# A change to a kernel

A Trainium2 kernel in raw Bass. Each change is traced through the code before it is run; then its result is given, and at the end why.

## The inputs

From the reference program:

~~~python
D_MODEL = 1024
BATCH = 1
SEQ = 256
DEPTH = 1
DEC_BATCH = 1
DEC_SEQ = 1024
PAST_LEN = 128
N_META = 16
D_MIX = D_MODEL
D_POOL = D_MIX // 4
POOL_WINDOWS = (2, 4, 8, 16)
N_POOL_GROUPS = len(POOL_WINDOWS)
D_POOL_GROUP = D_POOL // N_POOL_GROUPS
D_MLSTM = D_MIX - D_POOL
N_HEADS = 4
HEAD_DIM = D_MLSTM // N_HEADS
CHUNK = 64
CONV_K = 3
N_GATE = 4 * N_HEADS
N_IN = D_POOL + 4 * D_MLSTM + N_GATE
N_EXPERTS = 16
CAPACITY_FACTOR = 2
D_FF = D_MODEL
EPS = 1e-6
NEG = -1e30
kernel_name = "hybrid_pool_mlstm_ec_encoder"
_drawn_inputs = setup_inputs
def setup_inputs(seed: int = 0) -> dict:
    key = jax.random.key(seed)
    ks = jax.random.split(key, 20)
    f32 = jnp.float32
    nrm = lambda k, s, sc: jax.random.normal(k, s, f32) * sc
    gate_base = jnp.array([0.0, 0.0, 3.0, 3.0], f32)[None, :, None]
    return {
        "x_prompt": nrm(ks[0], (BATCH, SEQ, D_MODEL), 1.0),
        "x_sample": nrm(ks[1], (DEC_BATCH, DEC_SEQ, D_MODEL), 1.0),
        "meta_tokens": nrm(ks[2], (N_META, D_MODEL), 1.0),
        "norm1_g": 1.0 + nrm(ks[3], (DEPTH, D_MODEL), 0.02),
        "w_in": nrm(ks[4], (DEPTH, D_MODEL, N_IN), D_MODEL ** -0.5),
        "conv_w": nrm(ks[5], (DEPTH, CONV_K, 2 * D_MLSTM), CONV_K ** -0.5),
        "conv_b": nrm(ks[6], (DEPTH, 2 * D_MLSTM), 0.01),
        "gate_b": gate_base + nrm(ks[7], (DEPTH, 4, N_HEADS), 0.3),
        "pool_w": nrm(ks[8], (DEPTH, N_POOL_GROUPS, D_POOL_GROUP, D_POOL_GROUP), D_POOL_GROUP ** -0.5),
        "pool_scale": 1.0 + nrm(ks[9], (DEPTH, D_POOL), 0.02),
        "mh_norm_g": 1.0 + nrm(ks[10], (DEPTH, D_MLSTM), 0.02),
        "w_out": nrm(ks[11], (DEPTH, D_MIX, D_MODEL), D_MIX ** -0.5),
        "norm2_g": 1.0 + nrm(ks[12], (DEPTH, D_MODEL), 0.02),
        "w_router": nrm(ks[13], (DEPTH, D_MODEL, N_EXPERTS), D_MODEL ** -0.5),
        "w_gate": nrm(ks[14], (DEPTH, N_EXPERTS, D_MODEL, D_FF), D_MODEL ** -0.5),
        "w_up": nrm(ks[15], (DEPTH, N_EXPERTS, D_MODEL, D_FF), D_MODEL ** -0.5),
        "w_down": nrm(ks[16], (DEPTH, N_EXPERTS, D_FF, D_MODEL), D_FF ** -0.5),
        "final_g": 1.0 + nrm(ks[17], (D_MODEL,), 0.02),
    }
def setup_inputs(seed=0):
    import zlib
    import numpy as np
    out = dict(_drawn_inputs(seed))
    spreads = {}
    factors = {'norm1_g': 3.059,
     'conv_b': 37.131,
     'pool_scale': 4.212,
     'mh_norm_g': 11.78,
     'norm2_g': 3.659,
     'final_g': 8.214}
    for name, (base, spread) in spreads.items():
        noise = np.random.default_rng([zlib.crc32(name.encode()), seed]).standard_normal(out[name].shape)
        drawn = base * np.exp(spread * noise) if base else spread * noise
        out[name] = __import__('jax').numpy.asarray(drawn.astype(out[name].dtype))
    for name, factor in factors.items():
        out[name] = (out[name] * factor).astype(out[name].dtype)
    return out
~~~

## The kernel

This version passes the check below. Parts that the changes do not touch are left out, as marked.

~~~python
import math
import numpy as np
import concourse.bass as bass
from concourse import mybir
from concourse.alu_op_type import AluOpType as ALU
from contextlib import ExitStack
F32 = mybir.dt.float32
BF16 = mybir.dt.bfloat16
U32 = mybir.dt.uint32
ACT = mybir.ActivationFunctionType
AX = mybir.AxisListType
P = 128
# ... lines 13 to 18 left out
NT = -(-LEN // P)
# ... lines 20 to 28 left out
PAIR = 2 * HD
VW = HD + 1
NE = 16
Y_W = D_POOL + PAIR
CAP_P, CAP_S = 2 * 272 // NE, 2 * 1040 // NE
SLOTS = CAP_P + CAP_S
SB_ROWS = SLOTS - P
EPS = 1e-6
NEG = -1e30
LN_SCALE = math.log(HD ** -0.5)
ORDER_X = (1, 3, 0, 2) + tuple(range(4, NT))
# ... lines 40 to 45 stand in the diff
NR = BW + 4
KEPT = NT - 1
RING_F = 3
def layout():
    o, at = {}, 0
    for name, n in (("hT", KT * T), ("qT", 3 * T), ("kT", 3 * 1424), ("og", NT * PAIR), ("v", NT * 2 * VW + 2),
                    ("Cb", NT * 3 * VW + 1), ("W", 2 * KT * PAIR), ("q1h", 1424), ("Z", 1424), ("negM", T), ("scratch", 1888),
                    ("E", 512), ("Pm", 512), ("kw", 2 * PAIR), ("Cf", 3 * VW + 1), ("hh", 2 * PAIR), ("mhg", PAIR), ("pw", 2 * P), ("junk", HD)):
        o[name] = at
        at += n
    o["end"] = at
    return o
def bank_plan():
    keys = []
    for i in range(NT):
        keys += [("x", i, 0), ("x", i, 1)]
        keys += [("gt", i - 2)] if i > 1 else []
    keys += [("gt", NT - 2), ("gt", NT - 1), ("par",)]
    keys += [("u", j, c) for j in range(2) for c in range(3)]
    for p in range(2):
        for j in range(3):
            if p == 0 and j == 2:
                keys += [("rc", i) for i in range(NT)]
            keys += [("qk", p, 0, j, c) for c in range(3)]
        if p == 0:
            keys += [("po", j, g) for j in range(2) for g in range(3)]
        else:
            keys += [("vo", p, i, 1) for i in range(NT)]
        keys += [("qk", p, 1, j, c) for j in range(3) for c in range(3)]
        keys += [("vo", p, i, 0) for i in range(NT)]
        keys += [("kb", p, NT - 1)]
        for i in range(NT - 1, 0, -1):
            keys += [("kb", p, i - 1), ("cb0", p, i), ("cb1", p, i)]
# ... lines 79 to 102 stand in the diff
        self.eng, self.sem, self.n = eng, sem, 0
    def do(self, ins):
        ins.then_inc(self.sem, 1)
        self.n += 1
        return self.n
    def settle(self):
        self.eng.wait_ge(self.sem, self.n)
def encoder_program(nc, x_prompt, x_sample, meta, g1, w_in, conv_w, conv_b, gate_b, pool_w, pool_scale,
                    mh_g, w_out, g2, w_router, w_gate, w_up, w_down, final_g, rcount, y_all):
    plan, off = bank_plan(), layout()
    y_d = nc.dram_tensor("mixer_out", (T, Y_W), F32, kind="Internal").ap()
# ... lines 114 to 119 left out
    with ctx:
# ... lines 121 to 125 left out
        def area(name, n, parts=P, shift=0):
            a = off[name] + shift if isinstance(name, str) else name + shift
            return arena[0:parts, a:a + n]
        ident = sb("ident", [P, P])
# ... lines 130 to 138 left out
        banks = ctx.enter_context(nc.psum_tensor("bank", [P, 8, 512], F32))
        ps = [banks[:, b, :] for b in range(8)]
# ... lines 141 to 186 left out
        full = [sem(f"bank{b}_full") for b in range(8)]
        free = [sem(f"bank{b}_free") for b in range(8)]
# ... lines 189 to 199 left out
        act_step, dve_step, pool_step = sem("act_step"), sem("dve_step"), sem("pool_step")
# ... lines 201 to 212 left out
        own_full, own_free = [sem("own0_full"), sem("own1_full")], [sem("own0_free"), sem("own1_free")]
# ... lines 214 to 233 left out
        def multiplied(eng, key):
            b, k = plan[key]
            eng.wait_ge(full[b], k)
        def read_out(eng, key):
            b, k = plan[key]
# ... lines 239 to 255 left out
        yT_t, x2, t_t, tT_t = ([slab(2 * n + s) for s in range(2)] for n in range(4))
# ... lines 257 to 269 left out
        RANK_S = -(-CAP_S // 8) * 8
        RANKS = 2 * RANK_S
        JOINT_AT = (RANK_S - CAP_P) // 8
# ... lines 273 to 305 left out
        def load_y(sp, n):
            i = ORDER_B[n]
            if n >= 2:
                multiplied(sp, ("yT", n - 2, 1))
            sp.dma_start(y_t[n % 2], y_d[i * P:(i + 1) * P, :]).then_inc(y_in[n % 2], 16)
        def load_x3(sp, n):
            i = ORDER_B[n]
# ... lines 313 to 316 left out
        def x3_count(n):
            return 16 * sum(len(x_rows[ORDER_B[a]]) for a in range(n % 2, n + 1, 2))
# ... lines 319 to 345 left out
        with nc.Block() as block:
            @block.sync
            def _(sp):
# ... lines 349 to 362 left out
                def load_factors(m):
# ... lines 364 to 366 left out
                    for j, parts, h in ((0, slice(0, P), 0), (1, slice(0, 64), 0), (1, slice(64, P), 1), (2, slice(0, P), 1)):
                        src = fac_d[p, h::2, tile_cols(i)].unsqueeze(0).to_broadcast([parts.stop - parts.start, 2, P])
                        sp.dma_start(qf[n][parts, :, j, :], src).then_inc(fac_in[n], 16)
# ... lines 370 to 405 left out
                for n in range(3, len(w_blocks)):
# ... lines 407 to 417 left out
                    if n == 3:
# ... lines 419 to 424 left out
                        for p in range(2):
                            for j, parts, h in ((0, slice(0, P), 0), (1, slice(0, 64), 0), (1, slice(64, P), 1), (2, slice(0, P), 1)):
                                sp.dma_start(spc[parts, 6 * p + j:6 * p + 6:3, :],
                                             carry_d[:, 2 * p + h, :].unsqueeze(0).to_broadcast([parts.stop - parts.start, 2, NT])).then_inc(carry_in, 16)
# ... lines 429 to 461 left out
                for n in range(NT):
# ... lines 463 to 469 left out
                    if n == NT - BT - 1:
                        multiplied(sp, ("yT", n, 1))
                        load_expert(0)
                    i = ORDER_B[n]
# ... lines 474 to 477 left out
                for h in range(2):
                    read_out(sp, ("wo", NT - 1, h))
# ... lines 480 to 500 left out
            def _(pool):
                st = Steps(pool, pool_step)
                st.do(pool.memset(ident[:, :], 0.0))
                st.do(pool.memset(masks[:, :, :, :], 0.0))
                st.settle()
                pool.affine_select(out=ident[:, :], in_=ident[:, :], compare_op=ALU.not_equal, fill=1.0, base=0,
# ... lines 507 to 521 left out
                def shifted(out, a, lo, hi, d0, d1, parts=slice(0, P)):
                    st.do(pool.tensor_tensor(out[parts, lo:hi], a[parts, lo + d0:hi + d0], a[parts, lo + d1:hi + d1], ALU.add))
# ... lines 524 to 542 left out
                def normed_gate(n):
                    i = ORDER_B[n]
# ... lines 545 to 588 left out
                def add(n, h):
# ... lines 590 to 592 left out
                    read_out(pool, ("wo", n, h))
# ... lines 594 to 596 left out
                def weigh(n, h):
                    c = slice(512 * h, 512 * h + 512)
                    pool.wait_ge(x2_ready, 2 * n + h + 1)
                    if n + h == 0:
                        pool.wait_ge(g2_in, 16)
                    if n >= 2 and h == 0:
                        pool.wait_ge(t_out[n % 2], 16 * (n // 2))
                    st.do(pool.tensor_tensor(t_t[n % 2][:, c], x2[n % 2][:, c], g2b[:, c], ALU.mult))
                    st.settle()
                    pool.sem_inc(t_weighed, 1)
# ... lines 607 to 613 left out
                    st.do(pool.tensor_scalar(e, e, -1.0, 2.0, ALU.mult, ALU.add))
                    st.settle()
                    st.do(pool.tensor_tensor(r, r, e, ALU.mult))
                    st.settle()
                    pool.sem_inc(root_ready, 1)
                st.do(pool.memset(small[:, 92:93], -1.0))
                for n in range(NT):
                    m = n + HELD
                    if m < NT:
                        if ORDER_B[m] == EARLY:
                            pool.wait_ge(rs_ready, 3)
# ... lines 625 to 632 stand in the diff
                reciprocal_root(NT - 1)
                weigh(NT - 1, 1)
                multiplied(pool, ("wo", NT - 1, 1))
                for s in range(2):
                    pool.wait_ge(t_out[s], 16 * len(range(s, NT, 2)))
                for blk, n in BLKS:
                    pool.wait_ge(idx_ready, blk + 1)
                    pool.indirect_dma_start(out=xe[0:n, blk, :], out_offset=None, in_=t_d[:, :],
                                            in_offset=bass.IndirectOffsetOnAxis(ap=idxc[0:n, blk, 0:1], axis=0)).then_inc((xe_in, tail_in)[blk], 16)
                def gather(e, n_steps):
                    at = bass.ds(e, 1)
# ... lines 644 to 687 left out
            def _(act):
                st = Steps(act, act_step)
                def evac(key, out, src, func=ACT.Copy, **kw_):
                    b, k = plan[key]
                    act.wait_ge(full[b], k)
                    return act.activation(out, src(ps[b]), func, **kw_).then_inc(free[b], 1)
                def tail_out(key, out, func):
                    b, k = plan[key]
# ... lines 696 to 725 left out
                for i in range(NT):
# ... lines 727 to 731 left out
                    act.activation(small[:, 32 + i:33 + i], small[:, i:i + 1], ACT.Sqrt, scale=1.0 / D, bias=small[:, 94:95]).then_inc(sq_done, 1)
# ... lines 733 to 748 left out
                st.do(act.activation(R[2], R[2], ACT.Exp, scale=-1.0))
                st.settle()
                act.activation(R[2], R[2], ACT.Ln, bias=1.0).then_inc(rows_act, 1)
                for j in range(2):
                    for c, (lo, hi) in enumerate(CHUNKS):
                        b, k = plan[("u", j, c)]
# ... lines 755 to 766 left out
                def gate_rows(step):
# ... lines 768 to 770 left out
                    if step == 1:
                        rows_out(R[3], R[5], ACT.Exp, scale=-1.0)
                    if step == 2:
                        rows_out(negM, R[4], ACT.Copy, scale=-1.0)
# ... lines 775 to 779 left out
                def conv_centre(p, w, j):
# ... lines 781 to 785 left out
                    for c, (lo, hi) in enumerate(CHUNKS):
                        if n == 0:
                            gate_rows(c)
                        b, k = plan[("qk", p, w, j, c)]
# ... lines 790 to 795 left out
                    for n_seq, (lo, hi) in enumerate(REAL):
                        last = act.activation(qkT[w][:, j, lo:hi], Z[:, 1 + n_seq + lo:1 + n_seq + hi], ACT.Identity,
                                              scale=par[:, 12 + ct:13 + ct], bias=par[:, 36 + ct:37 + ct])
# ... lines 799 to 803 left out
                def weigh_keys(p, i, n):
                    b, k = plan[("kb", p, i)]
# ... lines 806 to 808 left out
                    if i:
                        for h in range(2):
                            r = row(1, 2 * p + h)
                            last = act.activation(kw[:, n % 2, h, :], ps[b][:, h * HD:(h + 1) * HD], ACT.Copy, scale=cols[:, i, 0, r:r + 1])
                    if i < KEPT:
# ... lines 814 to 817 left out
                        for h in range(2):
                            r = row(0, 2 * p + h)
                            last = act.activation(kept_keys[i][:, h * HD:(h + 1) * HD], ps[b][:, h * HD:(h + 1) * HD], ACT.Copy,
                                                  scale=cols[:, i, 0, r:r + 1])
# ... lines 822 to 846 left out
                for p in range(2):
# ... lines 848 to 872 left out
                    for i in range(NT):
                        b, k = plan[("vo", p, i, 0)]
                        if i == 0:
                            act.wait_ge(ones_set, 1)
                        if i == NT - 1:
                            tail_out(("vo", p, i, 0), v, ACT.Copy)
                            continue
# ... lines 880 to 894 left out
                def move(key, out, parts=P, w=512):
                    multiplied(act, key)
                    act.activation(out, ps[plan[key][0]][0:parts, 0:w], ACT.Copy).then_inc(free[plan[key][0]], 1)
                def halves(name, n, slots):
                    for h in range(2):
                        move((name, n, h), slots[n % 2][:, 512 * h:512 * h + 512])
                def exponentials(part):
                    lo, hi = PARTS[part]
                    act.wait_ge(soft_dve, part + 1)
                    act.activation(L[:, lo:hi, :], L[:, lo:hi, :], ACT.Exp).then_inc(soft_act, 1)
                def affinities(g):
                    lo, hi = AF_TILES[g]
                    src = ps[plan[("af", g)][0]]
                    if g == 0:
                        act.wait_ge(af_blank, 1)
                        multiplied(act, ("af", g))
                        act.activation(AF_two[32:TWO, LATE + lo * P:LATE + BOUND], src[0:NE, 0:BOUND - lo * P], ACT.Copy)
                    if g < 3:
                        move(("af", g), AF[:, lo * P:hi * P], NE, (hi - lo) * P)
                        return
                    multiplied(act, ("af", g))
                    b = plan[("af", g)][0]
                    act.activation(AF_two[32:TWO, LATE:LATE + hi * P], src[0:NE, 0:hi * P], ACT.Copy).then_inc(free[b], 1)
                def take_sum(n, h):
                    key = ("wo", n, h)
                    multiplied(act, key)
                    if h == 0 and n >= 2:
                        act.wait_ge(x2_out[n % 2], 16 * (n // 2))
                        act.wait_ge(t_ready, 2 * (n - 1))
                    b = plan[key][0]
                    if ORDER_B[n] == NT - 1:
                        w = 512 // QUARTERS
                        for g in range(QUARTERS):
                            c = slice(512 * h + g * w, 512 * h + (g + 1) * w)
                            last = act.activation(x2[n % 2][0:TAIL, c], ps[b][g * TAIL:(g + 1) * TAIL, 0:w], ACT.Copy)
                    else:
                        last = act.activation(x2[n % 2][:, 512 * h:512 * h + 512], ps[b][:, :], ACT.Copy)
                    if n + 1 < NT:
                        last.then_inc(free[b], 1)
                    else:
                        last.then_inc(x2_ready, 1)
                        act.wait_ge(x2_ready, 2 * n + h + 1)
                        act.sem_inc(free[b], 1)
                def square(n, h):
                    act.wait_ge(x2_ready, 2 * n + h + 1)
                    if n + h:
                        st.settle()
                    else:
                        act.wait_ge(y_raw, 2 * NT)
                    st.do(act.activation(junk_b[:, 0:512], x2[n % 2][:, 512 * h:512 * h + 512], ACT.Square, accum_out=small[:, 16 * h + n:16 * h + n + 1]))
                    st.settle()
                    if h == 0:
                        st.do(act.activation(small[:, 64 + n:65 + n], small[:, n:n + 1], ACT.Identity, scale=1.0 / D, bias=small[:, 94:95]))
                    else:
                        act.activation(small[:, 32 + n:33 + n], small[:, 16 + n:17 + n], ACT.Sqrt, scale=1.0 / D, bias=small[:, 64 + n:65 + n]).then_inc(x2_sq, 1)
                def scale(n):
                    act.wait_ge(root_ready, n + 1)
                    for h in range(2):
                        act.wait_ge(t_weighed, 2 * n + h + 1)
                        c = slice(512 * h, 512 * h + 512)
                        act.activation(t_t[n % 2][:, c], t_t[n % 2][:, c], ACT.Copy, scale=small[:, 48 + n:49 + n]).then_inc(t_ready, 1)
                def take_partial(n):
                    move(("lp", n), partial[n % 2], P, P)
                def take_logits(n):
                    multiplied(act, ("lg", n))
                    act.wait_ge(root_ready, n + 1)
                    b = plan[("lg", n)][0]
                    act.activation(L[:, ORDER_B[n], :], ps[b][:, 0:NE], ACT.Copy, scale=small[:, 48 + n:49 + n]).then_inc(free[b], 1)
# ... lines 963 to 999 stand in the diff
                take_sum(n, 1)
                square(n, 1)
                move(("tT", n, 1), tT_t[n % 2][:, 512:D])
                take_partial(n)
                take_logits(n)
                exponentials(2)
                scale(n)
                affinities(3)
                def silu_pair(e, fp):
                    act.wait_ge(gu_full, e * 4 + fp + 1)
                    act.wait_ge(hid_done, e * 4 + fp + 1)
# ... lines 1011 to 1020 left out
                def root_mean(i):
# ... lines 1022 to 1026 left out
                    act.activation(small[:, 16 + i:17 + i], small[:, i:i + 1], ACT.Sqrt, scale=1.0 / D, bias=small[:, 94:95]).then_inc(fin_sq, 1)
# ... lines 1028 to 1041 left out
                for blk, n in BLKS:
# ... lines 1043 to 1050 left out
                    act.activation(small[0:n, 38 + blk:39 + blk], small[0:n, 36 + blk:37 + blk], ACT.Sqrt, scale=1.0 / D, bias=small[0:n, 94:95]).then_inc(last_rms, 1)
            @block.vector
            def _(dve):
# ... lines 1054 to 1062 left out
                def move_xT(i):
                    multiplied(dve, ("x", i, 1))
                    b = plan[("x", i, 1)][0]
                    dve.tensor_copy(hT[:, 4:8, tile_cols(ORDER_X[i])], ps[b][:, :].rearrange("p (k t) -> p k t", k=4)).then_inc(free[b], 1)
                def move_gates(i):
                    tile = ORDER_X[i]
                    b, k = plan[("gt", i)]
# ... lines 1070 to 1163 left out
                def update_state(new, old, k0, k1, p, d, i):
                    for j in range(3):
                        b, k = plan[k0 if j < 2 else k1]
# ... lines 1167 to 1176 left out
                for p in range(2):
# ... lines 1178 to 1184 left out
                    if p == 0:
                        b, k = plan[("rc", NT - 1)]
# ... lines 1187 to 1197 left out
                    for i in range(NT):
# ... lines 1199 to 1209 left out
                        for h in range(2):
                            b, k = plan[("S", p, i, h)]
# ... lines 1212 to 1237 left out
                        dve.sem_inc(own_free[m % 2], 1)
# ... lines 1239 to 1244 left out
                def softmax_first(part, n):
                    lo, hi = PARTS[part]
                    Lp, sm = L[:, lo:hi, :], smx[:, lo:hi]
                    read_out(dve, ("lg", n))
# ... lines 1249 to 1251 left out
                def softmax_last(part):
                    lo, hi = PARTS[part]
                    Lp, sm = L[:, lo:hi, :], smx[:, lo:hi]
                    dve.wait_ge(soft_act, part + 1)
                    st.do(dve.tensor_reduce(sm, Lp, AX.X, ALU.add))
                    st.settle()
                    st.do(dve.reciprocal(sm, sm))
                    st.settle()
                    dve.tensor_tensor(Lp, Lp, sm.unsqueeze(2).to_broadcast([P, hi - lo, NE]), ALU.mult).then_inc(aff_ready, 1)
                def rank(part, r0, r1, parts=NE):
                    lo, hi, at = RANGES[part]
                    for r in range(r0, r1):
                        c = slice(at + 8 * r, at + 8 * r + 8)
                        top, where, row_ = vals_two[0:parts, c], inds_two[0:parts, c], AF_two[0:parts, lo:hi]
                        st.do(dve.max(top, row_))
                        st.settle()
                        st.do(dve.max_index(where, top, row_))
                        if r + 1 < rounds:
                            st.do(dve.match_replace(row_, top, row_, -1.0))
                        st.settle()
                def take_ranked(blk):
                    n = BLKS[blk][1]
                    multiplied(dve, ("ix", blk))
                    b = plan[("ix", blk)][0]
# ... lines 1276 to 1279 left out
                st.do(dve.memset(wr_wide, 0.0))
                for g in range(4):
                    q = slice(32 * g, 32 * g + 32)
                    st.do(dve.tensor_copy(stacked[q, :], ident[q, 32 * g:32 * g + NE]))
                dve.wait_ge(wr_in, 16)
                dve.wait_ge(g2c_in, 16)
                st.settle()
                dve.tensor_tensor(wr_wide[:, :, 0:NE], wr, g2c[:, :].unsqueeze(2).to_broadcast([P, KT, NE]), ALU.mult).then_inc(wide_ready, 1)
                dve.memset(AF_two[:, LATE:T], -1.0).then_inc(af_blank, 1)
                rounds = RANK_S // 8
                softmax_first(0, STEP_A - 1)
# ... lines 1291 to 1305 stand in the diff
                va, vb = vals[:, 0:CAP_S], vals[:, RANK_S:RANK_S + CAP_S][:, ::-1]
                ia, ib = inds[:, 0:CAP_S], inds[:, RANK_S:RANK_S + CAP_S][:, ::-1]
                rows, later, first = ranked[:, 0, 0:CAP_S], merge[:, 0, :], merge[:, 1, :]
                st.do(dve.tensor_scalar(rows, ia, float(RANGES[0][0]), None, ALU.add))
                st.do(dve.tensor_tensor(first, va, vb, ALU.is_ge))
                st.do(dve.tensor_scalar(later, ib, float(RANGES[1][0]), None, ALU.add))
                st.do(dve.tensor_tensor(ranked[:, 1, 0:CAP_S], va, vb, ALU.max))
                st.do(dve.tensor_copy(ranked[:, 0, CAP_S:SLOTS], inds_p[:, at_p:at_p + CAP_P]))
                st.do(dve.tensor_copy(ranked[:, 1, CAP_S:SLOTS], vals_p[:, at_p:at_p + CAP_P]))
                st.settle()
                st.do(dve.tensor_tensor(rows, rows, later, ALU.subtract))
# ... lines 1317 to 1336 left out
                def normed(i):
# ... lines 1338 to 1363 left out
                for fp in range(4):
                    hidden(NE - 1, fp)
                    for i in FIN_AT[fp]:
                        normed(i)
                for dp in range(4):
                    for i in FIN_AT[4 + dp]:
                        normed(i)
# ... lines 1371 to 1374 left out
                    dve.wait_ge(last_sq, blk + 1)
                    st.do(dve.tensor_tensor(small[0:n, 36 + blk:37 + blk], small[0:n, 32 + 2 * blk:33 + 2 * blk], small[0:n, 33 + 2 * blk:34 + 2 * blk], ALU.add))
                    st.settle()
                    dve.sem_inc(last_ms, 1)
                    dve.wait_ge(last_rms, blk + 1)
                    st.do(dve.reciprocal(small[0:n, 40 + blk:41 + blk], small[0:n, 38 + blk:39 + blk]))
                    st.settle()
                    dve.scalar_tensor_tensor(xl[0:n, blk, :], xl[0:n, blk, :], small[0:n, 40 + blk:41 + blk], fgb[0:n, :], ALU.mult, ALU.mult).then_inc(last_ready, 1)
            @block.tensor
            def _(pe):
                def bank(key):
# ... lines 1386 to 1391 stand in the diff
                        for g in range(QUARTERS):
                            last = pe.matmul(to[g * TAIL:(g + 1) * TAIL, 0:w], tokens(k), weights(k)[:, g * w:(g + 1) * w],
                                             start=k == 0, stop=k == KT - 1)
                    return last
                def output_gate(i):
                    src = tile_cols(ORDER_X[i])
                    for h in range(2):
                        read_out(pe, ("x", i, h))
                    if i == 0:
                        pe.wait_ge(w_slot_in[0], 16)
                        pe.wait_ge(gw_in, 16)
# ... lines 1403 to 1410 left out
                def gate_rows(i):
                    pe.wait_ge(o0_free, i + 1)
                    b = bank(("gt", i))
                    for r in range(2):
                        last = pe.transpose(ps[b][0:NR, r * P:(r + 1) * P], gtok[:, ORDER_X[i], r * NR:(r + 1) * NR], ident[:, :])
                    last.then_inc(full[b], 1)
                pe.wait_ge(ident_done, 1)
                for i in range(NT):
                    pe.wait_ge(xn_done, i + 1)
                    for h in range(2):
                        b = bank(("x", i, h))
                        for k in range(4):
                            c = (4 * h + k) * P
                            last = pe.transpose(ps[b][:, k * P:(k + 1) * P], xn[i % 2][:, c:c + P], ident[:, :])
# ... lines 1425 to 1433 left out
                b = bank(("par",))
                pe.transpose(ps[b][:, 0:48], prow[0:48, :], ident[0:48, 0:48]).then_inc(full[b], 1)
                pe.wait_ge(w_slot_in[1], 16)
                for j in range(2):
                    for c, (lo, hi) in enumerate(CHUNKS):
                        b = bank(("u", j, c))
# ... lines 1440 to 1442 left out
                def state_products(k0, k1, p, i, d):
                    read_out(pe, ("kb", p, i))
                    kwf = kept_keys[i] if d == 0 else kw[:, (p * (NT - 1) + NT - 1 - i) % 2, :, :].rearrange("p h d -> p (h d)")
                    b0 = bank(k0)
# ... lines 1447 to 1449 left out
                    b1 = bank(k1)
                    pe.matmul(ps[b1][:, 0:VW], kwf[:, 2 * P:3 * P], v[:, i, 1, :], start=True, stop=True).then_inc(full[b1], 1)
                def transpose_keys(key, i):
                    b = bank(key)
                    for j in range(3):
                        last = pe.transpose(ps[b][:, j * P:(j + 1) * P], kT[:, j, tile_cols(i)], ident[:, :])
                    last.then_inc(full[b], 1)
                def tokens_by_block(p, w, nb):
                    pe.wait_ge(w_slot_in[nb % 2], 16 * (nb // 2 + 1))
                    for i in range(NT):
                        b = bank(("vo", p, i, w))
                        if i == NT - 1:
                            tail_block(ps[b], lambda k: hT[:, k, LEN - TAIL:LEN], lambda k: Wb[nb % 2][:, k, :],
                                       PAIR // QUARTERS).then_inc(full[b], 1)
                            continue
# ... lines 1465 to 1467 left out
                def gate_columns():
                    pe.wait_ge(rows_ready, 1)
                    for i in range(NT):
                        b = bank(("rc", i))
                        for n, rr in enumerate((R[2], R[3], R[5])):
                            last = pe.transpose(ps[b][:, n * NR:(n + 1) * NR], rr[:, tile_cols(i)], ident[0:NR, 0:NR])
                        last.then_inc(full[b], 1)
                pe.wait_ge(masks_done, 1)
                for p in range(2):
                    for w in range(2):
                        nb = 2 + 3 * p + w * (1 + p)
                        pe.wait_ge(w_slot_in[nb % 2], 16 * (nb // 2 + 1))
                        for j in range(3):
                            if (p, w, j) == (0, 0, 2):
                                gate_columns()
                            for c, (lo, hi) in enumerate(CHUNKS):
                                b = bank(("qk", p, w, j, c))
# ... lines 1485 to 1490 left out
                        if p == 0 and w == 0:
                            pe.wait_ge(pw_ready, 1)
                            for j in range(2):
                                pe.wait_ge(mixed_ready, j + 1)
                                src = mixed[j]
                                for g in range(3):
                                    b = bank(("po", j, g))
# ... lines 1498 to 1503 left out
                    b, k = plan[("vo", p, NT - 1, 0)]
# ... lines 1505 to 1509 left out
                    for i in range(NT):
# ... lines 1511 to 1515 left out
                        scores = [ps[bank(("S", p, i, h))] for h in range(2)]
# ... lines 1517 to 1519 left out
                        if m >= 2:
                            pe.wait_ge(own_free[m % 2], m // 2)
# ... lines 1522 to 1525 left out
                        for h in range(2):
                            r = slice(64 * h, 64 * h + 64)
                            pe.matmul(scores[h][:, 0:P], kT[r, 1, c], qT[r, 1, c], start=False, stop=True).then_inc(full[plan[("S", p, i, h)][0]], 1)
# ... lines 1529 to 1534 left out
                        if i + 1 < NT:
                            state_products(("cf0", p, i), ("cf1", p, i), p, i, 0)
                        for half in range(2):
                            for h in range(2):
                                q = 2 * half + h
                                if half == 0:
                                    read_out(pe, ("S", p, i, h))
                                last = pe.matmul(set_[h][:, (1 - half) * VW:(2 - half) * VW], Pm[:, q * P:(q + 1) * P], v[:, i, h, :],
                                                 start=False, stop=True, skip_group_check=True)
                        last.then_inc(own_full[m % 2], 1)
                def bank(key):
# ... lines 1546 to 1551 stand in the diff
                        if ready is not None:
                            pe.wait_ge(ready, 2 * n + h + 1)
                        b = bank((name, n, h))
                        for k in range(4):
                            last = pe.transpose(ps[b][:, k * P:(k + 1) * P], source(4 * h + k), ident[:, :])
                        last.then_inc(full[b], 1)
                def transpose_y(n):
                    pe.wait_ge(y_in[n % 2], 16 * (n // 2 + 1))
                    pe.wait_ge(y_scaled_b, n + 1)
                    own = og[:, ORDER_B[n], :, :].rearrange("p h d -> p (h d)")
                    transposes("yT", n, lambda k: y_t[n % 2][:, k * P:(k + 1) * P] if k * P < Y_W else own[:, k * P - Y_W:(k + 1) * P - Y_W])
                def transpose_x(n, parts=(0, 1)):
                    transposes("tT", n, lambda k: x2[n % 2][:, k * P:(k + 1) * P], x2_ready, parts)
                def partial_logits(n):
                    if n == 0:
                        pe.wait_ge(wide_ready, 1)
                    read_out(pe, ("tT", n, 1))
                    b = bank(("lp", n))
                    for r in range(2):
                        for g in range(4):
                            k = 4 * r + g
                            last = pe.matmul(ps[b][32 * g:32 * g + 32, 0:P], wr_wide[:, k, :], tT_t[n % 2][:, k * P:(k + 1) * P], start=r == 0, stop=r == 1)
                    last.then_inc(full[b], 1)
                def logits(n):
# ... lines 1576 to 1584 stand in the diff
                        w = 512 // QUARTERS
                        for k in range(KT):
                            for g in range(QUARTERS):
                                last = pe.matmul(ps[b][g * TAIL:(g + 1) * TAIL, 0:w], yT_t[n % 2][:, k * P:k * P + TAIL],
                                                 wout[:, k, 512 * h + g * w:512 * h + (g + 1) * w], start=k == 0, stop=k == KT - 1)
                        last.then_inc(full[b], 1)
                        return
                    whole = n == NT - 1
                    if whole:
                        pe.wait_ge(x3_in[n % 2], x3_count(n))
                        pe.matmul(ps[b][:, :], ident[:, :], x_t[n % 2][:, 512 * h:512 * h + 512], start=True, stop=False)
                    for k in range(KT):
                        last = pe.matmul(ps[b][:, :], yT_t[n % 2][:, k * P:(k + 1) * P], wout[:, k, 512 * h:512 * h + 512],
                                         start=k == 0 and not whole, stop=k == KT - 1)
                        if k in between:
                            between[k]()
                    last.then_inc(full[b], 1)
                def affinities(g):
                    b = bank(("af", g))
                    lo, hi = AF_TILES[g]
                    for i in range(lo, hi):
                        last = pe.transpose(ps[b][0:NE, (i - lo) * P:(i - lo + 1) * P], L[:, i, :], ident[:, :])
                    last.then_inc(full[b], 1)
                def transpose_ranked(blk):
                    lo, hi = ((0, P), (P, SLOTS))[blk]
                    pe.wait_ge(ranked_ready, 1)
                    b = bank(("ix", blk))
                    for w in range(2):
                        last = pe.transpose(ps[b][0:hi - lo, w * NE:(w + 1) * NE], ranked[:, w, lo:hi], ident[0:NE, 0:NE])
                    last.then_inc(full[b], 1)
                def soft_affinities(part):
                    pe.wait_ge(aff_ready, part + 1)
                    for g in ((0, 1), (2,), (3,))[part]:
                        affinities(g)
                transpose_y(0)
# ... lines 1620 to 1658 stand in the diff
                    for a in range(2):
                        k = 2 * m + a
                        for blk in range(2):
                            last = pe.transpose(to[:, a, blk * P:(blk + 1) * P], xe[:, blk, k * P:(k + 1) * P], ident[:, :])
                    last.then_inc(t_full, 1)
                def gate_up(e, fp, beside=None):
                    if fp == 0:
                        pe.wait_ge(t_done, e * 4 + 3)
                    if fp % 2 == 0:
                        for s in (fp, fp + 1):
                            pe.wait_ge(slot_in[s], e * 16 + 16)
# ... lines 1670 to 1696 left out
                def transpose_results(e, m):
# ... lines 1698 to 1702 left out
                    for k in range(4):
                        last = pe.transpose(ps[7][0:n, k * P:(k + 1) * P], yeT[:, 4 * h + k, blk * P:blk * P + n], ident[:, :])
                    last.then_inc(o_full, 1)
                for blk in range(2):
                    pe.wait_ge((xe_in, tail_in)[blk], 16)
                    for m in range(4):
                        to = gathered(None, m)
                        for a in range(2):
                            k = 2 * m + a
                            last = pe.transpose(to[:, a, blk * P:(blk + 1) * P], xe[:, blk, k * P:(k + 1) * P], ident[:, :])
# ... lines 1713 to 1761 left out
~~~

## The check

Each version is built for the chip and then run in the instruction-level simulator with its race detector on. The run must end, and the outputs must be finite and agree with the reference within bounds. A version can fail by a data race, a semaphore race, a deadlock, NaN or inf, wrong values, a read of memory that it has not written, or a refusal by the build. The simulator fills memory that was never written with NaN and refuses most reads of bytes that still belong to an earlier tile.

## Change 1, to the kernel above

~~~diff
--- before.py
+++ after.py
@@ -40,6 +40,7 @@
 ORDER_B = tuple(range(BT, NT)) + tuple(range(BT))
 SPLIT = 8
 STEP_A, STEP_B = SPLIT - BT, NT - BT
+SHORT = ORDER_B.index(NT - 1)
 SOON = (STEP_A, STEP_B)
 CHUNKS = ((0, 512), (512, 1024), (1024, LEN))
 BW = 32
@@ -79,24 +80,31 @@
         for i in range(NT):
             keys += [("S", p, i, 0), ("S", p, i, 1)]
             keys += [("cf0", p, i), ("cf1", p, i)] if i + 1 < NT else []
+    mixed_keys = len(keys)
     keys += [("yT", 0, 0), ("yT", 0, 1)]
     for n in range(NT):
         normed = [("tT", n - 1, 0), ("tT", n - 1, 1)] if n else []
         mixer = [("yT", n + 1, 0), ("yT", n + 1, 1)] if n + 1 < NT else []
+        parts, sums = ([("lp", n - 1)], [("lg", n - 1)]) if n else ([], [])
         keys.append(("wo", n, 0))
-        keys += normed
         if n in SOON:
-            keys += [("lp", n - 1)] + mixer + [("lg", n - 1), ("wo", n, 1)]
+            keys += [("lg", n - 2)] if n == SHORT + 1 else []
+            keys += normed + parts + sums + mixer + [("wo", n, 1)]
             keys += {STEP_A: [("af", 0), ("af", 1)], STEP_B: [("af", 2)]}[n]
+        elif n == SHORT:
+            keys += mixer + normed + [("wo", n, 1)] + parts
         elif n == NT - 1:
-            keys += [("wo", n, 1), ("lp", n - 1), ("lg", n - 1), ("tT", n, 0)]
+            keys += normed + parts + [("wo", n, 1)] + sums + [("tT", n, 0)]
         else:
-            keys += mixer + ([("lp", n - 1)] if n else []) + [("wo", n, 1)] + ([("lg", n - 1)] if n else [])
+            keys += normed + parts + mixer + [("wo", n, 1)] + sums
     keys += [("tT", NT - 1, 1), ("lp", NT - 1), ("lg", NT - 1), ("af", 3), ("ix", 0), ("ix", 1)]
-    plan, used = {}, [0] * 4
+    plan, used = {}, [0] * 8
     for n, key in enumerate(keys):
-        used[n % 4] += 1
-        plan[key] = (n % 4, used[n % 4])
+        m = n - mixed_keys
+        b = m % 8 if m >= 0 and m % 8 > 3 else n % 4
+        b = key[1] if key[0] == "ix" else b
+        used[b] += 1
+        plan[key] = (b, used[b])
     return plan
 class Steps:
     def __init__(self, eng, sem):
@@ -625,8 +633,11 @@
                         normed_gate(m)
                     if n + 1 < NT:
                         add(n, 0)
-                        weigh(n, 0)
+                        if n != SHORT:
+                            weigh(n, 0)
                         add(n, 1)
+                        if n == SHORT:
+                            weigh(n, 0)
                         weigh(n, 1)
                         reciprocal_root(n)
                 weigh(NT - 1, 0)
@@ -963,37 +974,48 @@
                 halves("yT", 0, yT_t)
                 last_norm(1)
                 for n in range(NT - 1):
-                    if n in SOON:
+                    if n == SHORT:
+                        take_sum(n, 0)
+                        halves("yT", n + 1, yT_t)
+                        halves("tT", n - 1, tT_t)
+                        take_sum(n, 1)
+                        take_partial(n - 1)
+                        square(n, 0)
+                        square(n, 1)
+                        take_logits(n - 1)
+                        scale(n - 1)
+                        continue
+                    if n == STEP_A:
                         act.activation(small[:, 91:92], small[:, 94:95], ACT.Exp)
+                    if n:
                         halves("tT", n - 1, tT_t)
-                    take_sum(n, 0)
-                    if n in SOON:
+                        if n != STEP_A:
+                            scale(n - 1)
                         take_partial(n - 1)
-                    elif n:
-                        halves("tT", n - 1, tT_t)
-                    halves("yT", n + 1, yT_t)
                     if n in SOON:
                         take_logits(n - 1)
-                        exponentials(SOON.index(n))
-                        scale(n - 1)
-                    elif n:
-                        take_partial(n - 1)
-                    square(n, 0)
+                    if n == STEP_A:
+                        exponentials(0)
+                    take_sum(n, 0)
+                    halves("yT", n + 1, yT_t)
                     if n == STEP_A:
                         affinities(0)
                         affinities(1)
+                        scale(n - 1)
                     elif n == STEP_B:
-                        affinities(2)
+                        exponentials(1)
                     elif n:
                         take_logits(n - 1)
+                    square(n, 0)
+                    if n == STEP_B:
+                        affinities(2)
                     take_sum(n, 1)
                     square(n, 1)
-                    if n + 1 not in SOON:
-                        scale(n)
                 n = NT - 1
                 halves("tT", n - 1, tT_t)
+                scale(n - 1)
+                take_partial(n - 1)
                 take_sum(n, 0)
-                take_partial(n - 1)
                 take_logits(n - 1)
                 square(n, 0)
                 move(("tT", n, 0), tT_t[n % 2][:, 0:512])
@@ -1291,15 +1313,17 @@
                 softmax_last(0)
                 for g in (0, 1):
                     read_out(dve, ("af", g))
-                rank(0, 0, rounds - 3)
+                rank(0, 0, rounds - 4)
                 softmax_first(1, STEP_B - 1)
+                rank(0, rounds - 4, rounds - 3)
                 softmax_last(1)
                 rank(0, rounds - 3, rounds)
                 read_out(dve, ("af", 2))
-                rank(1, 0, JOINT_AT - 1)
+                rank(1, 0, JOINT_AT - 2)
                 softmax_first(2, NT - 1)
+                rank(1, JOINT_AT - 2, JOINT_AT - 1)
+                softmax_last(2)
                 rank(1, JOINT_AT - 1, JOINT_AT)
-                softmax_last(2)
                 read_out(dve, ("af", 3))
                 rank(1, JOINT_AT, rounds, TWO)
                 at_p = RANK_S + 8 * JOINT_AT
@@ -1386,6 +1410,8 @@
                     b, k = plan[key]
                     if k > 1:
                         pe.wait_ge(free[b], k - 1)
+                    elif b > 3:
+                        pe.wait_ge(own_free[(b - 4) // 2], NT)
                     return b
                 def tail_block(to, tokens, weights, w):
                     for k in range(KT):
@@ -1546,6 +1572,8 @@
                     b, k = plan[key]
                     if k > 1:
                         pe.wait_ge(free[b], k - 1)
+                    elif b > 3:
+                        pe.wait_ge(own_free[(b - 4) // 2], NT)
                     return b
                 def transposes(name, n, source, ready=None, parts=(0, 1)):
                     for h in parts:
@@ -1576,9 +1604,10 @@
                     read_out(pe, ("lp", n))
                     b = bank(("lg", n))
                     pe.matmul(ps[b][:, 0:NE], partial[n % 2], stacked, start=True, stop=True).then_inc(full[b], 1)
-                def keep_busy(count):
+                def keep_busy(count, key):
+                    b = bank(key)
                     for _ in range(count):
-                        pe.matmul(ps[7][:, 0:P], ident[:, :], ident[:, :], start=True, stop=True)
+                        pe.matmul(ps[b][:, P:2 * P], ident[:, :], ident[:, :], start=True, stop=True)
                 def project(n, h, between={}):
                     b = bank(("wo", n, h))
                     if ORDER_B[n] == NT - 1:
@@ -1620,39 +1649,40 @@
                 pe.wait_ge(wout_in, 16)
                 for n in range(NT - 1):
                     read_out(pe, ("yT", n, 1))
-                    if n in SOON:
-                        project(n, 0, {5: lambda: transpose_x(n - 1)})
+                    if n == SHORT:
+                        project(n, 0)
+                        transpose_y(n + 1)
+                        transpose_x(n - 1)
+                        project(n, 1)
                         partial_logits(n - 1)
+                    elif n in SOON:
+                        between = {2: lambda: transpose_x(n - 1), 4: lambda: partial_logits(n - 1), 6: lambda: logits(n - 1)}
+                        if n == SHORT + 1:
+                            between[0] = lambda: logits(n - 2)
+                        project(n, 0, between)
                         transpose_y(n + 1)
-                        logits(n - 1)
-                        project(n, 1, {5: lambda: soft_affinities(SOON.index(n))})
+                        project(n, 1, {(0, 5)[SOON.index(n)]: lambda: soft_affinities(SOON.index(n))})
                     elif n:
-                        project(n, 0)
-                        transpose_x(n - 1)
+                        project(n, 0, {3: lambda: transpose_x(n - 1), 6: lambda: partial_logits(n - 1)})
                         transpose_y(n + 1)
-                        partial_logits(n - 1)
-                        if ORDER_B[n] == NT - 1:
-                            project(n, 1)
-                            logits(n - 1)
-                        else:
-                            project(n, 1, {1: lambda: logits(n - 1)})
+                        project(n, 1, {0: lambda: logits(n - 1)})
                     else:
                         project(n, 0)
                         transpose_y(n + 1)
                         project(n, 1)
                 n = NT - 1
                 read_out(pe, ("yT", n, 1))
-                project(n, 0, {5: lambda: transpose_x(n - 1)})
-                project(n, 1, {0: lambda: partial_logits(n - 1), 2: lambda: logits(n - 1), 5: lambda: transpose_x(n, (0,))})
+                project(n, 0, {2: lambda: transpose_x(n - 1), 5: lambda: partial_logits(n - 1)})
+                project(n, 1, {0: lambda: logits(n - 1), 3: lambda: transpose_x(n, (0,))})
                 transpose_x(n, (1,))
                 partial_logits(n)
                 logits(n)
-                keep_busy(10)
+                keep_busy(10, ("af", 3))
                 soft_affinities(2)
-                keep_busy(36)
+                keep_busy(34, ("ix", 0))
                 transpose_ranked(0)
                 transpose_ranked(1)
-                keep_busy(14)
+                keep_busy(14, ("af", 3))
                 def transpose_rows(e, m):
                     pe.wait_ge(t_done, e * 4 + m)
                     to = gathered(e, m)
~~~

### Trace

1. The diff, hunk by hunk.
- `SHORT = ORDER_B.index(NT - 1)`.
- `bank_plan`: new key order after `mixed_keys`, eight banks instead of four, `ix` pinned to banks 0 and 1.
- Pool: at `SHORT`, `weigh(n, 0)` moves behind `add(n, 1)`.
- ACT: `take_sum`, `halves`, `scale`, `take_logits`, `exponentials` and `affinities` are reordered.
- DVE: `rank` calls are split at other rounds around the softmax parts.
- PE: both `bank` functions gain a wait on `own_free` for the first use of banks 4 to 7. `keep_busy` takes a key and writes columns 128:256 of its bank. `project` gets new `between` tables.

2. Sizes. The capacities use 272 and 1040 rows, and `CHUNKS` ends at LEN. LEN = 1312 then gives NT = 11 and TAIL = 32. BT is on a left-out line. With BT = 2, STEP_A = 6, STEP_B = 9 and SHORT = 8. In general SHORT = 10 - BT = STEP_B - 1, so the relations do not depend on BT.

3. Is the bank map consistent? Counting `mixed_keys`:
- Gates and x: 22 + 9 + 3 = 34, and u adds 6, giving 40.
- Pass p = 0: 9 + 11 + 6 + 9 + 11 + 1 + 30 + 42 = 119.
- Pass p = 1: 9 + 11 + 9 + 11 + 1 + 30 + 42 = 113.

The total is 272, a multiple of 8. So `n % 4` equals `m % 4`, and the bank is simply m % 8 for every key but `ix`.

4. Does the PE issue keys in plan order?
- Trip 0: wo, yT1, yT1, wo, at m = 2..5.
- Trip 1: `project(1, 0, {3: transpose_x, 6: partial_logits})` gives wo 6, tT 7 and 8, lp 9. Then yT 10 and 11, wo 12, lg 13. The plan's else branch is the same.
- Trip 6: wo 46, tT 47 and 48, lp 49, lg 50, yT 51 and 52, wo 53, af 54 and 55. It matches.
- Trip 8: wo 64, yT 65 and 66, tT 67 and 68, wo 69, lp 70. It matches.
- Trip 9: wo 71, lg(7) 72 through `between[0]`, tT 73 and 74, lp 75, lg(8) 76, yT 77 and 78, wo 79, af2 80. It matches.
- Trip 10: wo 81, tT 82 and 83, lp 84, wo 85, lg 86, tT 87, then tT 88, lp 89, lg 90, af3 91, ix.

Every interleaved product lies in another bank than the open `wo` group, so no `start` clears its bits.

5. First use of banks 4 to 7. yT(1,1) is m = 4 and waits `own_free[0] >= 11`. wo(1,0) is m = 6 and waits `own_free[1] >= 11`. DVE does `dve.sem_inc(own_free[m % 2], 1)` over 22 steps, 11 for each set, so the value is reachable and final. The assignment of banks to sets is on a left-out line. The formula `(b - 4) // 2` fits two banks per set. In practice m = 4 to 7 wait for both sets.

6. Can PE and ACT block each other over a bank eight keys back? Trip 8 writes banks 0..6, last used by m = 56..62. ACT's trip 7 reads all of those. wo(9,0) needs m = 63, lg(6), taken in trip 7. wo(9,1), m = 79, needs m = 71, which is `take_sum(9, 0)`; ACT does that before anything depending on wo(9,1). af0, m = 54, needs m = 46, read by `take_sum(6, 0)` before `affinities(0)`. af2 needs lg(7), already taken. None closes a cycle.

7. At SHORT, ACT calls `take_logits(7)` before leaving trip 8, yet the PE issues logits(7) only inside `project(9, 0)`. What does the PE need to arrive there? It needs yT(9,1) read (`halves("yT", n + 1, yT_t)` is earlier on ACT), lp(7) read (`take_partial(n - 1)` is earlier), m = 63 freed and m = 64 freed. All precede it, so this closes.

8. `scale(7)` now ends trip 8. It needs `root_ready >= 8` and `t_weighed >= 16`, from Pool trip 7. Pool's `weigh(7, 0)` waits for the store of t(5), and `scale(5)` ran in trip 6. `take_sum(8, 0)` wants t_ready >= 14: scales 0..6, the last at the start of trip 7. `take_sum(6, 0)` wants 10: scales 0..4, before the postponed scale(5). `take_sum(10, 0)` wants 18 and has 20.

9. SP could block if storing t(7) preceded a load that scale(7) needs: y(9) through logits(7), and x3(8) through `square(8, 0)`. The SP body is partly left out. In the old order scale(8) also stood behind `halves("yT", 10)`, so the load of y two ahead already had to come before the t store. x3(8) is likely issued in trip 6 or earlier. No printed line shows a block.

10. Slot reuse. tT_t of n-1 overwrites n-3, whose lp was taken. partial(6) overwrites partial(4), whose lg(4) was taken in trip 5. yT_t(8) overwrites yT_t(6), and `take_sum(6, 1)` has waited for wo(6,1). x2(7) overwrites x2(5); tT(5) was moved in trip 6 and t_ready covers Pool's read. Pool's later `weigh(8, 0)` has its x2_ready and t_out waits unchanged.

11. Softmax. Part 0 needs lg 0..5, and `exponentials(0)` follows `take_logits(5)`. Part 1 needs lg 6, 7, 8: trips 7, 8 and 9, all before `exponentials(1)`. DVE reaches `softmax_first(1)` without needing af2. The rank splits cover rounds 0..17 and 0..12, then 12..17, with no gap. `softmax_last(2)` needs only `exponentials(2)`.

12. `keep_busy`. The first call waits as af3 does (bank 3, after tT(9,1)) and is overwritten by two whole transposes. The second holds bank 0 after tT(10,1) was read; columns 128:256 miss the 32 columns of ix. The third writes bank 3 while DVE may be reading ix in banks 0 and 1, so there is no bank collision, which the Trainium skill's PSUM page would make an error. Does anything guard ACT's read of af3, given that `bank` waits only for k-1? DVE's `read_out(dve, ("af", 3))` precedes ranked_ready, and `transpose_ranked` waits on that. Ordered.

13. Last readers of banks 4 to 7 are lp(9), wo(10,1), lg(9) and tT(10,0), all on ACT. They are done before tT(10,1) is freed, and the PE has waited for that before the expert phase.

14. Forecast. The riskiest new access is the third `keep_busy` on bank 3, closed by the ranked_ready chain and by af3 falling on bank 3 (272 + 91 = 363, 363 % 4 = 3). Next comes the late `scale(7)`, closed by steps 7 and 8. The remaining doubt is in unseen SP lines and any unseen use of full or free of banks 4 to 7. The version is expected to pass.

Verdict before the run: it passes the check (chance of passing: 83 in 100).

### Result

The version passed the check. It also gave the right result on a Trainium2 chip.

## Why change 1 passed

A near version failed with a data race:

~~~text
PsumBankConflict: PSUM bank conflict (core 0): PE WRITE(bank) and the earlier DVE READ(bank) both use PSUM bank 5, partitions 0-31, and nothing orders them: the earlier instruction is DVE instruction #623 and engine PE is only synchronized with DVE instructions through #621.
Prior Instruction I-3857 : DVE TensorCopy out=[dt.float32@gatec_set+16:[[32, 36], [1, 16]]] in=[dt.float32@bank_set+2576:[[4096, 36], [1, 16]]]  update:S[dve_step]++1
[cut]
~~~

From that version to this one:

~~~diff
--- before.py
+++ after.py
@@ -103,4 +103,5 @@
         m = n - mixed_keys
         b = m % 8 if m >= 0 and m % 8 > 3 else n % 4
+        b = key[1] if key[0] == "ix" else b
         used[b] += 1
         plan[key] = (b, used[b])
~~~

Likely the easiest place to break is the handover from `transpose_ranked` to the expert phase. With NT = 11 and 272 keys before the new order, `("ix", 0)` and `("ix", 1)` stand at m = 92 and 93. By `m % 8` they would take banks 4 and 5. The line `b = key[1] if key[0] == "ix" else b` moves them to banks 0 and 1.

The near version lacks only that line. Its message shows a DVE TensorCopy into `gatec_set`, 36 partitions by 16 columns, from element 2576 = 5 × 512 + 16. That is bank 5, columns 16 to 31: the second transpose (w = 1) of block 1, with SLOTS - P = 164 - 128 = 36 rows. A later PE write to bank 5 knew DVE only through #621, not #623. The message does not name the write's line; it is likely in the expert phase, whose semaphores do not follow the plan.

With the pin, the last planned users of banks 4 to 7 are lp(9), wo(10,1), lg(9) and tT(10,0). ACT reads all four before it frees tT(10,1), for which `partial_logits(n)` waits. The message gives the ordering rule. The Trainium skill's PSUM page says such an overlap of two engines in one bank and quadrant is a hardware error.

The trace in hindsight. The forecast was right. Step 13 decided it: no planned reader of banks 4 to 7 is left on DVE when the expert phase starts. Steps 1 and 12 saw `ix` in banks 0 and 1, but no step asked what the pin prevents, and step 14 ranked the third `keep_busy` as the riskiest access. The 272 keys, the m values of trips 0, 1 and 10 and the `t_ready` counts recount correctly.

Step 9's date for x3(8), step 5's pairing of banks with `own_free`, and step 12's "two whole transposes" rest on left-out lines. The passing run bears out that SP does not block and that the bank pairing orders the first uses; it does not show the tile count in af3.

To carry over. When a PSUM rotation is widened onto banks that a later phase drives with its own semaphores, find each such bank's last reader and its engine, and check that the later phase's first write is ordered after that read.
